# A change to a kernel

A Trainium2 kernel in Tile for eight cores. Each change is traced through the code before it is run; then its result is given, and at the end why.

## The inputs

From the reference program:

~~~python
D_MODEL = 1024
BATCH = 1
SEQ = 256
DEPTH = 2
GRID_W = 64
CTX_LEN = 256
LN_EPS = 1e-5
HEAD_DIM = 64
N_HEADS_A = D_MODEL // (2 * HEAD_DIM)
V_DIM = 2 * HEAD_DIM
QK_W = N_HEADS_A * 2 * HEAD_DIM
V_W = N_HEADS_A * V_DIM
ATTN_OUT = V_W
ATTN_SCALE = HEAD_DIM ** -0.5
Q_BLOCK = 128
ROPE_BASE = 10000.0
ROPE_AXIS_PAIRS = HEAD_DIM // 4
CHUNK = 128
SGU_GROUPS = 4
SGU_W = D_MODEL // 2
SGU_GC = SGU_W // SGU_GROUPS
AB_IN = 2 * QK_W + V_W + 2 * SGU_W
AB_OUT = ATTN_OUT + SGU_W
AB_SPLITS = [QK_W, 2 * QK_W, 2 * QK_W + V_W, 2 * QK_W + V_W + SGU_W]
POOL_WINDOWS = (2, 4, 8, 16)
N_POOL_GROUPS = len(POOL_WINDOWS)
POOL_W = D_MODEL
POOL_GC = POOL_W // N_POOL_GROUPS
P_HEADS = 8
N_KEYS = 128
N_EXPERTS = N_KEYS * N_KEYS
P_TOPK = 16
D_KEY = 256
D_KEY_HALF = D_KEY // 2
PEER_BLOCK = 128
kernel_name = 'hybrid_diffattn_sgu_pool_peer_trunk'
~~~

The reference program's inputs, by name, type and shape, before any split over the cores:

~~~text
x: bfloat16 [1, 256, 1024]
c: bfloat16 [1, 1024]
ctx: bfloat16 [1, 256, 1024]
c_ctx: bfloat16 [1024]
ada_w: bfloat16 [2, 1024, 6144]
ada_b: bfloat16 [2, 6144]
ln_g: bfloat16 [2, 2, 1024]
ln_b: bfloat16 [2, 2, 1024]
ab_w_in: bfloat16 [1, 1024, 4096]
ab_w_out: bfloat16 [1, 1536, 1024]
diff_lam: bfloat16 [1, 4, 64]
diff_norm_g: bfloat16 [1, 128]
sgu_ln_g: bfloat16 [1, 512]
sgu_ln_b: bfloat16 [1, 512]
sgu_w: bfloat16 [1, 4, 128, 128]
sgu_b: bfloat16 [1, 4, 128]
pool_w_in: bfloat16 [1, 1024, 1024]
pool_w_grp: bfloat16 [1, 4, 256, 256]
pool_scale: bfloat16 [1, 1024]
pool_w_out: bfloat16 [1, 1024, 1024]
peer_wq: bfloat16 [2, 1024, 2048]
peer_keys: bfloat16 [2, 8, 2, 128, 128]
peer_u: bfloat16 [2, 16384, 1024]
peer_v: bfloat16 [2, 16384, 1024]
~~~

## The kernel

This version passes the check below. Parts that the changes do not touch are left out, as marked.

~~~python
import contextlib
import math
import numpy as np
import ml_dtypes
import concourse.bass as bass
from concourse import mybir
import concourse.kernels.custom_comms.mesh as mesh
BF = mybir.dt.bfloat16
F32 = mybir.dt.float32
U16 = mybir.dt.uint16
ACT = mybir.ActivationFunctionType
ALU = mybir.AluOpType
AX = mybir.AxisListType
RG = [list(range(8))]
ALPHA = 4.0 ** 0.25
EPS = 1e-5
LAM_INIT = 0.8 - 0.6 * math.exp(0.0)
# ... lines 18 to 24 stand in the diff
    return {
        "sgu_w": (None, s4, None, None),
        "sgu_b": (None, s4, None),
        "sgu_ln_g": (None, s8),
        "sgu_ln_b": (None, s8),
        "pool_w_in": (None, None, s4),
        "pool_w_grp": (None, s4, None, "hbm"),
        "pool_scale": (None, s8),
        "pool_w_out": (None, s8, None),
# ... lines 34 to 38 left out
def _consts():
# ... lines 40 to 45 left out
    cosT = np.cos(ang).T[idx].astype(np.float32)
    sinT = np.sin(ang).T[idx].astype(np.float32)
# ... lines 48 to 54 left out
    for g, w in enumerate((2, 4, 8, 16)):
# ... lines 56 to 68 left out
def kernel(tc, ins, outs):
    nc = tc.nc
    dr = {k: nc.inline_tensor(np.ascontiguousarray(v), name="c_" + k) for k, v in _consts().items()}
    out = outs[0]
    pid = nc.sync.partition_id()
    V, T, S, G = nc.vector, nc.tensor, nc.scalar, nc.gpsimd
    with contextlib.ExitStack() as st:
# ... lines 76 to 85 left out
        def sb(shape, dt, name, tag=None):
            return P.tile(shape, dt, name=nm(name), tag=tag or name)
        def wk(shape, dt, tag):
            return W2.tile(shape, dt, name=nm(tag), tag=tag)
        def pu(shape, dt=F32):
            return PU.tile(shape, dt, name=nm("pu"), tag="U")
        def pv(shape, dt=F32):
            return PV.tile(shape, dt, name=nm("pv"), tag="V")
        def pt(shape, dt=BF):
            return PT.tile(shape, dt, name=nm("pt"), tag="T")
        def evac(o, i, k):
            if k % 2 == 0:
                V.tensor_copy(o, i)
            else:
                S.copy(o, i)
        hist = []
        SYNC = mybir.DependencyInfo(mybir.DependencyClass.Sync, mybir.DependencyReason.DATA)
        def ld(o, i, after=None, depth=0):
            d = nc.sync.dma_start(o, i).ins
            if after is not None:
                tc.add_manual_dep(d, after.name, SYNC, reason="paced load")
            n = 2
            for x in o.shape:
                n *= x
            if depth:
# ... lines 111 to 117 stand in the diff
            return d
        def bc(ap, n, ax):
            sh = list(ap.shape)
            sh.insert(ax, n)
            return ap.unsqueeze(ax).to_broadcast(sh)
        S.preload_act_table_set(GELU)
        craw = sb([128, 2, 8], BF, "craw")
        ld(craw[:, 0, :], ins["c"][0].rearrange("(p k) -> p k", p=128))
        ld(craw[:, 1, :], ins["c_ctx"][:].rearrange("(p k) -> p k", p=128))
        R2 = sb([128, 16384], BF, "early", "R2")
        R4 = sb([128, 16384], BF, "early2", "R4")
        adv = ins["ada_w"][:].rearrange("l (p k) n -> l p k n", p=128)
        A0a = R2[:, 0:2048].rearrange("p (k n) -> p k n", k=8)
        ld(A0a, adv[0, :, :, bass.ds(pid * 256, 256)])
        cA = sb([128, 128], BF, "cA")
        ld(cA[:], dr["cA"][:])
        ident = cA[:, 0:128]
        brA = sb([12, 128], BF, "brA")
        ld(brA[0:2, :], ins["ada_b"][0, bass.ds(pid * 256, 256)].rearrange("(m p) -> m p", p=128))
        xs = R2[:, 10240:12288].rearrange("p (b d) -> p b d", b=2)
        ld(xs, ins["x"][0].rearrange("(b p) d -> p b d", p=128))
        cs = R2[:, 12288:14336].rearrange("p (b d) -> p b d", b=2)
        ld(cs, ins["ctx"][0].rearrange("(b p) d -> p b d", p=128))
        ld(brA[2:6, :], ins["ada_b"][0, bass.ds(pid * 512 + 2048, 512)].rearrange("(m p) -> m p", p=128))
        ld(brA[6:12, :], ins["ada_b"][1, bass.ds(pid * 768, 768)].rearrange("(m p) -> m p", p=128))
        def tcols(rows, n, name):
            p = pt([128, n])
            T.transpose(p[:], rows, ident[0:n, 0:n])
            c = sb([128, n], F32, name)
            V.tensor_copy(c[:], p[:])
            return c
        wz = sb([128, 512], BF, "wz")
        V.memset(wz[:], 0.0)
        epst = sb([128, 1], F32, "epst")
        V.memset(epst[:], EPS)
        def warm(n):
# ... lines 154 to 160 stand in the diff
        sil = sb([128, 8, 2], BF, "sil")
        V.tensor_scalar(sil[:].rearrange("p k s -> p s k"), th[:], 0.5, None, ALU.mult)
        bA0 = tcols(brA[0:2, :], 2, "bA0")
        def ada(Aw, n, bias, ns, name):
            pm = pv([128, n, ns])
            for m in range(n):
                for k in range(8):
                    T.matmul(pm[:, m, :], Aw[:, k, m * 128:(m + 1) * 128], sil[:, k, 0:ns], start=(k == 0), stop=(k == 7))
            src = sb([128, n, ns], F32, name + "s")
            e = V.tensor_tensor(src[:], pm[:], bc(bias, ns, 2), ALU.add).ins
            M = sb([128, 8, n * ns], F32, name)
            mesh.tile_mesh_allgather_device(tc, M[:], src[:].rearrange("p m s -> p (m s)"), "R p m -> S p R m", replica_groups=RG)
            return M[:].rearrange("p r (m s) -> p (r m) s", s=ns), e
        M0a, ev = ada(A0a, 2, bA0[:], 2, "M0a")
        wv = ins["ab_w_in"][0].rearrange("(k p) n -> p k n", p=128)
        wsg = R2[:, 2048:3072].rearrange("p (k n) -> p k n", k=8)
        ld(wsg[:, :, 0:64], wv[:, :, bass.ds(pid * 64 + 3072, 64)], after=ev)
        ld(wsg[:, :, 64:128], wv[:, :, bass.ds(pid * 64 + 3584, 64)])
        win = R2[:, 3072:6144].rearrange("p (k s n) -> p k s n", k=8, s=3)
        for s in range(2):
            ld(win[:, :, s, :], wv[:, :, bass.ds(pid * 128 + s * 1024, 128)], depth=3)
        cB = sb([128, 128, 16], BF, "cB", "GT")[:].rearrange("p a b -> p (a b)")[:, 0:1280].bitcast(U16)
        ld(cB, dr["cB"][:], depth=3)
# ... lines 184 to 187 left out
        ld(win[:, :, 2, :], wv[:, :, bass.ds(pid * 128 + 2048, 128)], depth=3)
        lamr = sb([128, 4, 64], BF, "lamr")
        ld(lamr[:], ins["diff_lam"][0].partition_broadcast(128), depth=3)
        A0b = R2[:, 6144:10240].rearrange("p (k n) -> p k n", k=8)
        for h in range(4):
            ld(A0b[:, h * 2:h * 2 + 2], adv[0, :, h * 2:h * 2 + 2, bass.ds(pid * 512 + 2048, 512)], depth=3)
        sgw = sb([128, 128], BF, "sgw")
        ld(sgw[:], ins["sgu_w"][0, 0], depth=3)
        sgl = sb([128, 2, 64], BF, "sgl")
        ld(sgl[:, 0, :], ins["sgu_ln_g"][0].partition_broadcast(128), depth=3)
        ld(sgl[:, 1, :], ins["sgu_ln_b"][0].partition_broadcast(128), depth=3)
        brB = sb([67, 128], BF, "brB")
        ld(brB[0:32, :], ins["ln_g"][:].rearrange("l s (k p) -> (l s k) p", p=128), depth=3)
        ld(brB[32:64, :], ins["ln_b"][:].rearrange("l s (k p) -> (l s k) p", p=128), depth=3)
        ld(brB[64:65, :], ins["diff_norm_g"][:], depth=3)
        ld(brB[65:66, :], ins["sgu_b"][0], depth=3)
        ld(brB[66:67, :], ins["pool_scale"][:], depth=3)
# ... lines 205 to 219 stand in the diff
            ld(keys[l][:], ins["peer_keys"][l, 0].rearrange("h k d -> k h d"), depth=3)
# ... lines 221 to 236 stand in the diff
        pwi = R4[:, 6144:8192].rearrange("p (k n) -> p k n", k=8)
        for h in range(2):
# ... lines 239 to 281 stand in the diff
        sqj = sb([128, 128], F32, "sqj")
        pA = pv([128, 2, 128])
# ... lines 284 to 289 stand in the diff
                T.matmul(pqk[:, s, :], win[:, k, s, :], hx[:, k, :], start=(k == 0), stop=(k == 7))
        for b in range(2):
            S.activation(gA[:, b, 64:128], pA[:, b, 64:128], ACT.Gelu_apprx_tanh, accum_out=sst[:, b, 0:1])
            S.activation(gA[:, b, 0:64], pA[:, b, 0:64], ACT.Gelu_apprx_tanh)
            S.activation(sqj[:, 0:64], gA[:, b, 64:128], ACT.Square, accum_out=sst[:, b, 1:2])
        sall = sb([128, 8, 4], F32, "sall")
        mesh.tile_mesh_allgather_device(tc, sall[:], sst[:].rearrange("p b s -> p (b s)"), "R p m -> S p R m", replica_groups=RG)
        S.preload_act_table_set(LN_EXP)
        qk = gd_[:, 512:1024].rearrange("p (s n) -> p s n", s=2)
        S.copy(qk, pqk[:])
        pkc = pv([128, 256])
        for k in range(8):
            T.matmul(pkc[:], win[:, k, 1, :], hc[:, k, :], start=(k == 0), stop=(k == 7))
        prot = pu([128, 512])
        T.matmul(prot[:], rot, qk.rearrange("p s t -> p (s t)"), start=True, stop=True)
        kT = gd_[:, 1024:1536]
        S.copy(kT[:, 0:256], pkc[:])
        t1 = R4[:, 14336:15360].bitcast(F32).rearrange("p (s n) -> p s n", s=2)
        V.tensor_tensor(t1, pqk[:], bc(cosT, 2, 1), ALU.mult)
        t2 = R4[:, 15360:16384].bitcast(F32).rearrange("p (s n) -> p s n", s=2)
        V.tensor_tensor(t2, prot[:].rearrange("p (s t) -> p s t", s=2), bc(sinT, 2, 1), ALU.mult)
        qT = sb([128, 256], BF, "qT")
        V.tensor_tensor(qT[:], t1[:, 0, :], t2[:, 0, :], ALU.add)
        V.tensor_tensor(kT[:, 256:512], t1[:, 1, :], t2[:, 1, :], ALU.add)
        pvv = pt([128, 4, 128], F32)
        for j in range(4):
            src = hc if j < 2 else hx
            for k in range(8):
                T.matmul(pvv[:, j, :], src[:, k, (j % 2) * 128:(j % 2) * 128 + 128], win[:, k, 2, :], start=(k == 0), stop=(k == 7))
        lp = sb([128, 2, 64], F32, "lp")
        G.tensor_tensor(lp[:], lamr[:, 0:4:2, :], lamr[:, 1:4:2, :], ALU.mult)
        iotaE = sb([128, 128, 16], BF, "iotaE")
# ... lines 322 to 327 stand in the diff
        rst = sb([128, 2], F32, "rst")
# ... lines 329 to 354 stand in the diff
        bB = tcols(brB[:], 67, "bB")
# ... lines 356 to 416 stand in the diff
        def rscatter(o, i, stream):
            mesh.tile_mesh_einops_device(tc, o, i, reduce="R p S f -> S p f", op=ALU.add, replica_groups=RG, stream=stream)
        def out_half(chunks, gate, b, hook):
            pfv = pf[:, b].rearrange("p s k t -> p k s t")
            pys = []
            for hh in range(2):
                py = pv([128, 4, 128])
                for d4 in range(4):
                    for ci, (l, r) in enumerate(chunks):
                        T.matmul(py[:, d4, :], l(hh * 4 + d4), r, start=(ci == 0), stop=(ci == len(chunks) - 1))
                    if (hh, d4) == (1, 1):
                        hook()
                pyv = py[:].rearrange("p k (s t) -> p k s t", s=8)
                if hh == 0:
                    for kk in range(4):
                        S.activation(pfv[:, kk], pyv[:, kk], ACT.Identity, scale=gate[:, kk:kk + 1])
                else:
                    V.tensor_tensor(pfv[:, 4:8], pyv, gate[:, 4:8].unsqueeze(2).unsqueeze(3).to_broadcast([128, 4, 8, 16]), ALU.mult)
            rscatter(rs[:, b].rearrange("p k t -> p (k t)"), pf[:, b].rearrange("p s k t -> p s (k t)"), b)
        def out_full(chunks, gate):
            pfs = pf[:].rearrange("p b s k t -> p (b s k t)").rearrange("p (s b k t) -> p s b k t", s=8, b=2, k=8)
            pfv = pfs.rearrange("p s b k t -> p k b s t")
            for d2 in range(4):
                py = pv([128, 2, 256])
                for dd in range(2):
                    for ci, (l, r) in enumerate(chunks):
                        T.matmul(py[:, dd, :], l(d2 * 2 + dd), r, start=(ci == 0), stop=(ci == len(chunks) - 1))
                pyv = py[:].rearrange("p k (b s t) -> p k b s t", b=2, s=8)
                for dd in range(2):
                    k = d2 * 2 + dd
                    if d2 % 2 == 0:
                        S.activation(pfv[:, k], pyv[:, dd], ACT.Identity, scale=gate[:, k:k + 1])
                    else:
                        V.tensor_scalar(pfv[:, k], pyv[:, dd], gate[:, k:k + 1], None, ALU.mult)
            rscatter(rs[:].rearrange("p b k t -> p (b k t)"), pfs.rearrange("p s b k t -> p s (b k t)"), 0)
        zz = sb([128, 2, 2, 8, 16], F32, "zz")
        zc = sb([128, 2, 8, 16], F32, "zc")
        zA = sb([128, 2, 8, 16], F32, "zA")
        xg = sb([128, 2, 8, 16], F32, "xg")
        ho = sb([128, 2, 8, 16], BF, "ho")
        msb = sb([128, 2, 16], F32, "msb")
        rsd = sb([128, 2, 16], F32, "rsd")
        def bcv(ap, n):
            return ap.unsqueeze(1).unsqueeze(3).to_broadcast([128, n, 8, 16])
        def norm_a(res, lo, hi):
            sl = slice(lo, hi)
            n = hi - lo
            V.scalar_tensor_tensor(zz[:, 0, sl], res[:, sl], ALPHA, rs[:, sl], ALU.mult, ALU.add)
            S.activation(zz[:, 1, sl], zz[:, 0, sl], ACT.Square)
            s2 = wk([128, 2, 2, 16], F32, "s2")
            for q in range(2):
                V.tensor_reduce(s2[:, q, 0:n], zz[:, q, sl].rearrange("p b k t -> p b t k"), AX.X, ALU.add)
            pm = pt([128, 2, 2, 16], F32)
            T.matmul(pm[:, :, 0:n], ones[:], s2[:, :, 0:n], start=True, stop=True)
            return pm
        def norm_b(pm, lo, hi, A, B, o):
            sl = slice(lo, hi)
            n = hi - lo
            ms = msb[:, sl]
            V.tensor_copy(ms, pm[:, 0, 0:n])
            m2 = wk([128, 2, 16], F32, "m2")
            V.tensor_tensor(m2[:, 0:n], ms, ms, ALU.mult)
            V.tensor_tensor(m2[:, 0:n], pm[:, 1, 0:n], m2[:, 0:n], ALU.subtract)
            S.activation(rsd[:, sl], m2[:, 0:n], ACT.Ln, bias=epst[:])
            S.activation(rsd[:, sl], rsd[:, sl], ACT.Exp, scale=-0.5)
            sh = [128, n, 8, 16]
            rb = rsd[:, sl].unsqueeze(2).to_broadcast(sh)
# ... lines 484 to 490 stand in the diff
            return H
        def residual(gi, name):
            x = sb([128, 2, 8, 16], F32, name)
            rb = rsd[:].unsqueeze(2).to_broadcast([128, 2, 8, 16])
            G.tensor_tensor(xg[:], zc[:], bcv(lng[:, gi * 8:gi * 8 + 8], 2), ALU.mult)
# ... lines 496 to 510 stand in the diff
            for h in range(2):
# ... lines 512 to 518 stand in the diff
        p = pt([128, 8, 2, 16])
        for k in range(8):
            T.transpose(p[:, k].rearrange("p b t -> p (b t)"), xo32[:, k * 128:(k + 1) * 128], ident[0:32, 0:32])
# ... lines 522 to 528 stand in the diff
            for h in range(2):
                for k in range(8):
                    T.matmul(pq[:, h, :].rearrange("p (r t) -> p r t", r=8), wq[l][:, k, h * 128:h * 128 + 128], H[:, :, k, :], start=(k == 0), stop=(k == 7))
            q = wk([128, 2, 128], BF, "q")
            S.copy(q[:], pq[:])
            s = pv([128, 2, 128])
            for h in range(2):
                T.matmul(s[:, h, :], q[:, h, :], keysT[l][:, h, :], start=True, stop=True)
            return s
        def topk(s):
            tv = wk([128, 2, 16], F32, "tv")
            ti = wk([128, 2, 16], U16, "ti")
            tmp = wk([128, 2, 128], F32, "tmp")
# ... lines 542 to 547 left out
            cand = wk([128, 70], F32, "cand")
            X = wk([128, 70], F32, "X")
            Xe = X[:].bitcast(BF).rearrange("p (n w) -> p n w", w=2)
            Xi = X[:].bitcast(U16).rearrange("p (n w) -> p n w", w=2)
            pi = wk([128, 16], U16, "pi")
            for h in range(2):
                V.max_index(ti[:, h, 0:8], tv[:, h, 0:8], s[:, h, :])
            for (a0, a1, nb, o) in RECT:
                na = a1 - a0
                sh = [128, na, nb]
                V.tensor_tensor(cand[:, o:o + na * nb].rearrange("p (a b) -> p a b", b=nb),
                                tv[:, 0, a0:a1].unsqueeze(2).to_broadcast(sh), tv[:, 1, 0:nb].unsqueeze(1).to_broadcast(sh), ALU.add)
            nb0 = wk([128, 1], F32, "nb0")
            V.tensor_scalar(nb0[:], cand[:, 0:1], -1.0, None, ALU.mult)
            S.activation(Xe[:, :, 0], cand[:], ACT.Exp, bias=nb0[:])
            for h in range(2):
                V.max_index(ti[:, h, 8:16], tv[:, h, 8:16], tmp[:, h, :])
            t8 = wk([128, 2, 8], F32, "t8")
            c2 = wk([128, 70], F32, "c2")
            V.max(t8[:, 0, :], cand[:])
            V.tensor_scalar(pi[:], ti[:, 0, :], 128.0, 128.0, ALU.mult, ALU.add)
            V.match_replace(c2[:], t8[:, 0, :], cand[:], NEG)
            for (a0, a1, nb, o) in RECT:
                na = a1 - a0
                sh = [128, na, nb]
                V.tensor_tensor(Xi[:, o:o + na * nb, 1].rearrange("p (a b) -> p a b", b=nb),
                                pi[:, a0:a1].unsqueeze(2).to_broadcast(sh), ti[:, 1, 0:nb].unsqueeze(1).to_broadcast(sh), ALU.add)
            V.max(t8[:, 1, :], c2[:])
            Y = wk([128, 70], F32, "Y")
            V.scalar_tensor_tensor(Y[:], cand[:], t8[:, 1, 7:8], X[:], ALU.is_ge, ALU.mult)
            y16 = wk([128, 16], F32, "y16")
            Y2 = wk([128, 70], F32, "Y2")
# ... lines 580 to 584 left out
            ab = wk([128, 2, 16], U16, "ab")
            V.tensor_scalar(ab[:, 0, :], yi, 7, None, ALU.logical_shift_right)
            V.tensor_scalar(ab[:, 1, :], yi, 127, None, ALU.bitwise_and)
            Zg = wk([128, 1], F32, "Zg")
            V.tensor_reduce(Zg[:], ye, AX.X, ALU.add)
            PK = wk([128, 3, 16], BF, "PK")
            V.tensor_scalar(PK[:, 0, :], ab[:, 0, :], -1.0, None, ALU.add)
            V.tensor_copy(PK[:, 1, :], ab[:, 1, :])
            V.reciprocal(Zg[:], Zg[:])
            V.tensor_scalar(PK[:, 2, :], ye, Zg[:, 0:1], None, ALU.mult)
            return PK
        def send_picks(PK, b):
            pk = pt([48, 128])
            T.transpose(pk[:], PK[:].rearrange("p x k -> p (x k)"), ident)
            ss = wk([48, 128], BF, "ss")
            S.copy(ss[:], pk[:])
            sd = wk([128, 3, 16], BF, "sd")
            mesh.tile_mesh_alltoall_device(tc, sd[:], ss[:], "R (x k) (S t) -> S (R k) x t", sizes={"k": 16}, replica_groups=RG, stream=b)
            return sd
        def onehots(sd):
            Bo = sb([128, 128, 16], BF, "Bo")
            Ao = sb([128, 128, 16], BF, "Ao")
            sh = [128, 128, 16]
            V.tensor_tensor(Bo[:], iotaE[:], sd[:, 1, :].unsqueeze(1).to_broadcast(sh), ALU.is_equal)
            V.tensor_tensor(Ao[:], iotaE[:], sd[:, 0, :].unsqueeze(1).to_broadcast(sh), ALU.is_equal)
            V.tensor_tensor(Ao[:], Ao[:], sd[:, 2, :].unsqueeze(1).to_broadcast(sh), ALU.mult)
            return Ao, Bo
        def gates(Ao, Bo, b):
            GT = sb([128, 128, 16], BF, "GT")
            for t4 in range(4):
                pG = pv([128, 4, 128])
                for tt in range(4):
                    T.matmul(pG[:, tt, :], Bo[:, :, t4 * 4 + tt], Ao[:, :, t4 * 4 + tt], start=True, stop=True)
                S.copy(GT[:, :, t4 * 4:t4 * 4 + 4].rearrange("p i t -> p t i"), pG[:])
            Gd = wk([128, 8, 256], BF, "Gd")
            mesh.tile_mesh_alltoall_device(tc, Gd[:], GT[:].rearrange("p (S i) t -> p S (i t)", S=8), replica_groups=RG, stream=b)
            return Gd
        def weigh(act, Gd, b):
            for i4 in range(4):
                a = act[:, b, i4 * 4:i4 * 4 + 4, :].rearrange("p i (r t) -> p i r t", r=8)
# ... lines 625 to 631 stand in the diff
                b, i4 = divmod(c, 4)
                p = pu([128, 4, 128])
                for ii in range(4):
                    for k in range(8):
                        T.matmul(p[:, ii, :].rearrange("p (r t) -> p r t", r=8), uT[l][:, i4 * 4 + ii, k, :], H[b][:, :, k, :], start=(k == 0), stop=(k == 7))
                pend.append((p, b, i4))
            def ugelu(n):
                for _ in range(n):
                    p, b, i4 = pend.pop(0)
# ... lines 641 to 674 stand in the diff
            out_half([((lambda d, i=i: vS[l][:, i, d * 128:d * 128 + 128]), act[:, 1, i, :]) for i in range(16)], gate, 1, hook)
# ... lines 676 to 697 stand in the diff
                for k4 in range(4):
# ... lines 699 to 705 stand in the diff
                ld(u1[:, i], uview[1, :, i], after=w0 if i == 0 else None, depth=3)
            queue_u(1, u1)
            load_q(1)
            vS[1] = sb([128, 16, 1024], BF, "vS1", "R4")
            for i in range(6):
                ld(vS[1][:, i], vview[1, :, i], depth=3)
# ... lines 712 to 721 stand in the diff
        pm = norm_a(res, 1, 2)
        norm_b(pm, 1, 2, f1[0], f1[1], ho)
        H = gather("x2H")
        res = residual(1, "x2")
        F(2)
        Hk = sb([128, 2, 16, 128], BF, "Hk", "act")[:, 0].rearrange("p k (r b t) -> p (k r b t)", r=8, b=2).rearrange("p (k r b t) -> p k r b t", k=8, r=8, b=2)
        for b in range(2):
            src = H[:, :, b].rearrange("p r k t -> p k r t")
            hk = V.tensor_copy(Hk[:, 0:4, :, b, :], src[:, 0:4]).ins
            S.copy(Hk[:, 4:8, :, b, :], src[:, 4:8])
        load_v1(6, 10, hk)
        pz = pv([128, 2, 128])
        Hn = Hk.rearrange("p k r b t -> p k (r b t)")
        for a in range(2):
            for k in range(8):
                T.matmul(pz[:, a, :], Hn[:, k, a * 128:a * 128 + 128], Wc[:, k, :], start=(k == 0), stop=(k == 7))
        z2 = sb([128, 2, 128], BF, "z2")
        V.tensor_copy(z2[:], pz[:])
        pm2 = pv([128, 256])
        for a in range(2):
            T.matmul(pm2[:], z2[:, a, :], pmb[:, a, :], start=(a == 0), stop=(a == 1))
        mT = sb([128, 256], BF, "mT")
# ... lines 744 to 754 stand in the diff
        norm_b(pm, 1, 2, lng[:, 24:32], lnb[:, 24:32], ob)
        po_ = pt([128, 2, 128])
        for b in range(2):
            T.transpose(po_[:, b], ob[:, b].rearrange("p k t -> p (k t)"), ident)
        oc = sb([128, 2, 128], BF, "oc", "z2")
        V.tensor_copy(oc[:], po_[:])
        OA = sb([128, 8, 2, 8, 16], BF, "OA", "H")[:].rearrange("p r b k t -> p r b (k t)")
        mesh.tile_mesh_allgather_device(tc, OA.rearrange("p r b f -> p r (b f)"), oc[:].rearrange("p b f -> p (b f)"), "R p f -> S p R f", replica_groups=RG)
        ov = out[0].rearrange("(R b t) (k p) -> k t R b p", b=2, t=16, p=128)
        for k in range(8):
            nc.sync.dma_start(out=ov[k], in_=OA[k * 16:k * 16 + 16])
~~~

## The check

Each version is built for the chip and then run in the instruction-level simulator with its race detector on. The run must end, and the outputs must be finite and agree with the reference within bounds. A version can fail by a data race, a semaphore race, a deadlock, NaN or inf, wrong values, a read of memory that it has not written, or a refusal by the build. The simulator fills memory that was never written with NaN and refuses most reads of bytes that still belong to an earlier tile. Tile gives a tile its slot at its first write; tiles of one tag take their slots in the order in which the code first writes them, while other ready work may be reordered; a deadlock over slots is found when the kernel is built.

## Change 1, to the kernel above

~~~diff
--- before.py
+++ after.py
@@ -18,7 +18,6 @@
 NEG = -3.0e38
 LN_EXP = "natural_log_exp_and_others"
 GELU = "gelu_apprx_tanh_and_others"
-PACE = 1 << 20
 def input_shard_spec():
     s8 = ("core_a", "core_b", "hbm")
     s4 = ("core_a", "core_b")
@@ -111,7 +110,7 @@
                 acc = n
                 for (pd, pn) in reversed(hist):
                     acc += pn
-                    if acc > PACE:
+                    if acc > (depth << 18):
                         tc.add_manual_dep(d, pd.name, SYNC, reason="paced load")
                         break
             hist.append((d, n))
@@ -154,7 +153,7 @@
             p = pt([128, 512], F32)
             for _ in range(n):
                 T.matmul(p[:], wz[:, 0:128], wz[:], start=True, stop=True)
-        warm(9)
+        warm(12)
         th = sb([128, 2, 8], F32, "th")
         S.activation(th[:], craw[:], ACT.Tanh, scale=0.5)
         V.scalar_tensor_tensor(th[:], th[:], 1.0, craw[:], ALU.add, ALU.mult)
@@ -205,15 +204,10 @@
         uview = ins["peer_u"][:].rearrange("l (i p) d -> l p i d", p=128)
         vview = ins["peer_v"][:].rearrange("l (i p) d -> l p i d", p=128)
         R3 = sb([128, 16, 1024], BF, "R3")
-        for i in range(0, 4):
-            ld(R3[:, i], uview[0, :, i], depth=3)
         wo_ = sb([128, 128, 16], BF, "wo_", "Bo")[:].rearrange("p a b -> p (a b)")
         woa = wo_[:, 0:1024]
-        ld(woa, ins["ab_w_out"][0, bass.ds(pid * 128, 128), :], depth=3)
         wob = wo_[0:64, 1024:2048]
-        ld(wob, ins["ab_w_out"][0, bass.ds(pid * 64 + 1024, 64), :], depth=3)
         xo32 = sb([128, 128, 16], BF, "xo32", "Ao")[0:32].rearrange("p a b -> p (a b)")[:, 0:1024]
-        ld(xo32, ins["x"][0, bass.ds(pid * 32, 32), :], depth=3)
         keys, wq = [None, None], [None, None]
         def load_q(l):
             keys[l] = sb([128, 2, 128], BF, "keys%d" % l)
@@ -221,16 +215,14 @@
             wq[l] = sb([128, 8, 256], BF, "wq%d" % l, "wq")
             for h in range(2):
                 ld(wq[l][:, h * 4:h * 4 + 4], ins["peer_wq"][l].rearrange("(k p) n -> p k n", p=128)[:, h * 4:h * 4 + 4], depth=3)
-        for i in range(4, 10):
+        ld(woa, ins["ab_w_out"][0, bass.ds(pid * 128, 128), :], depth=3)
+        ld(wob, ins["ab_w_out"][0, bass.ds(pid * 64 + 1024, 64), :], depth=3)
+        ld(xo32, ins["x"][0, bass.ds(pid * 32, 32), :], depth=3)
+        for i in range(0, 6):
             ld(R3[:, i], uview[0, :, i], depth=3)
         load_q(0)
-        for i in range(10, 16):
+        for i in range(6, 16):
             ld(R3[:, i], uview[0, :, i], depth=3)
-        uT = [None, None]
-        vS = [None, None]
-        vS[0] = sb([128, 16, 1024], BF, "vS0", "R2")
-        for i in range(16):
-            ld(vS[0][:, i], vview[0, :, i], depth=3)
         A1 = R4[:, 0:6144].rearrange("p (k n) -> p k n", k=8)
         for h in range(4):
             ld(A1[:, h * 2:h * 2 + 2], adv[1, :, h * 2:h * 2 + 2, bass.ds(pid * 768, 768)], depth=3)
@@ -239,43 +231,49 @@
             ld(pwi[:, h * 4:h * 4 + 4], ins["pool_w_in"][0].rearrange("(k p) n -> p k n", p=128)[:, h * 4:h * 4 + 4], depth=3)
         pwg = sb([128, 2, 128], BF, "pwg")
         ld(pwg[:], ins["pool_w_grp"][0, 0].rearrange("(k p) n -> p k n", p=128), depth=3)
+        uT = [None, None]
+        vS = [None, None]
+        vS[0] = sb([128, 16, 1024], BF, "vS0", "R2")
         pwo = sb([128, 1024], BF, "pwo")
-        ld(pwo[:], ins["pool_w_out"][0], depth=3)
         pmb = sb([128, 2, 256], BF, "pmb")
-        ld(pmb[:], dr["pool"][bass.ds((pid // 2) * 256, 256), :].rearrange("(k p) n -> p k n", p=128), depth=3)
+        def load_v0(ev):
+            for i in range(16):
+                ld(vS[0][:, i], vview[0, :, i], after=ev if i == 0 else None, depth=4)
+            ld(pwo[:], ins["pool_w_out"][0], depth=2)
+            ld(pmb[:], dr["pool"][bass.ds((pid // 2) * 256, 256), :].rearrange("(k p) n -> p k n", p=128), depth=2)
         fill = []
-        def F(n):
+        def F(n, eng=None):
             for _ in range(min(n, len(fill))):
-                fill.pop(0)()
+                fill.pop(0)(eng)
         def queue_u(l, raw):
             uT[l] = sb([128, 16, 8, 128], BF, "uT_%d" % l, "uT")
-            def chunk(i):
+            def chunk(i, eng):
                 p = pt([128, 8, 128])
                 for k in range(8):
                     T.transpose(p[:, k, :], raw[:, i, k * 128:(k + 1) * 128], ident)
-                evac(uT[l][:, i, :, :], p[:], i)
-            fill.extend([(lambda i=i: chunk(i)) for i in range(16)])
+                evac(uT[l][:, i, :, :], p[:], i if eng is None else eng)
+            fill.extend([(lambda eng, i=i: chunk(i, eng)) for i in range(16)])
         queue_u(0, R3)
         sc1 = sb([128, 8, 2], F32, "sc1")
         hx = R4[:, 10240:12288].rearrange("p (k n) -> p k n", k=8)
         hc = R4[:, 12288:14336].rearrange("p (k n) -> p k n", k=8)
-        pts = []
-        for si, src in enumerate((xs, cs)):
-            for h in range(2):
-                p = (pt if (si, h) == (1, 1) else pu)([128, 4, 256], BF)
+        def xt(si, src, dst):
+            ps_ = []
+            for h in range(2):
+                p = pu([128, 4, 256], BF)
                 for k in range(4):
                     for b in range(2):
                         T.transpose(p[:, k, b * 128:(b + 1) * 128], src[:, b, (h * 4 + k) * 128:(h * 4 + k + 1) * 128], ident)
-                pts.append(p)
-        V.tensor_scalar(sc1[:], M0a[:, 8:16, :], 1.0, None, ALU.add)
-        for si, dst in enumerate((hx, hc)):
+                ps_.append(p)
+            if si == 0:
+                V.tensor_scalar(sc1[:], M0a[:, 8:16, :], 1.0, None, ALU.add)
             for h in range(2):
                 for k in range(h * 4, h * 4 + 4):
-                    p = pts[si * 2 + h]
                     if h == 0:
-                        V.tensor_scalar(dst[:, k, :], p[:, k % 4, :], sc1[:, k, si:si + 1], M0a[:, k, si:si + 1], ALU.mult, ALU.add)
+                        V.tensor_scalar(dst[:, k, :], ps_[h][:, k % 4, :], sc1[:, k, si:si + 1], M0a[:, k, si:si + 1], ALU.mult, ALU.add)
                     else:
-                        S.activation(dst[:, k, :], p[:, k % 4, :], ACT.Identity, bias=M0a[:, k, si:si + 1], scale=sc1[:, k, si:si + 1])
+                        S.activation(dst[:, k, :], ps_[h][:, k % 4, :], ACT.Identity, bias=M0a[:, k, si:si + 1], scale=sc1[:, k, si:si + 1])
+        xt(0, xs, hx)
         gd_ = wk([128, 8, 256], BF, "Gd")[:].rearrange("p a b -> p (a b)")
         gA = gd_[:, 0:512].bitcast(F32).rearrange("p (b n) -> p b n", b=2)
         sst = sb([128, 2, 2], F32, "sst")
@@ -284,6 +282,7 @@
         for b in range(2):
             for k in range(8):
                 T.matmul(pA[:, b, :], hx[:, k, b * 128:b * 128 + 128], wsg[:, k, :], start=(k == 0), stop=(k == 7))
+        xt(1, cs, hc)
         pqk = pv([128, 2, 256])
         for s in range(2):
             for k in range(8):
@@ -322,6 +321,15 @@
         G.tensor_copy(iotaE[:], bc(iota, 16, 2))
         ones = sb([128, 128], F32, "ones")
         G.memset(ones[:], 1.0 / 1024)
+        def fold(gi, sc, sh, name):
+            A = sb([128, 8], F32, name + "A")
+            B = sb([128, 8], F32, name + "B")
+            s1 = wk([128, 8], F32, "fs")
+            G.tensor_scalar(s1[:], sc, 1.0, None, ALU.add)
+            G.tensor_tensor(A[:], lng[:, gi * 8:gi * 8 + 8], s1[:], ALU.mult)
+            G.tensor_tensor(B[:], lnb[:, gi * 8:gi * 8 + 8], s1[:], ALU.mult)
+            G.tensor_tensor(B[:], B[:], sh, ALU.add)
+            return A[:], B[:]
         aoT = sb([128, 2, 8, 16], BF, "aoT")
         asc = sb([128, 8, 512], BF, "asc", "act")
         ssq = sb([128, 2], F32, "ssq")
@@ -329,26 +337,78 @@
         Z = sb([128, 2, 2], F32, "Z")
         mx = sb([128, 4], F32, "mx")
         rz = sb([128, 2, 2], F32, "rz")
-        for b in range(2):
-            for m in range(2):
-                pS = pu([128, 512])
-                T.matmul(pS[:], qT[m * 64:m * 64 + 64, b * 128:b * 128 + 128], kT[m * 64:m * 64 + 64, :], start=True, stop=True)
-                c = b * 2 + m
-                V.tensor_reduce(mx[:, c:c + 1], pS[:], AX.X, ALU.max)
-                V.tensor_scalar(mx[:, c:c + 1], mx[:, c:c + 1], -0.125, None, ALU.mult)
-                S.activation(asc[:, b * 4 + m], pS[:], ACT.Exp, bias=mx[:, c:c + 1], scale=0.125, accum_out=Z[:, b, m:m + 1])
-            if b == 0:
-                vv = gd_[:, 1536:2048].rearrange("p (s n) -> p s n", s=4)
-                ls = sb([128, 2], F32, "ls")
-                V.tensor_reduce(ls[:], lp[:], AX.X, ALU.add)
-                le = sb([128, 2], F32, "le")
-                S.activation(le[:], ls[:], ACT.Exp)
-                lam = sb([128, 1], F32, "lam")
-                V.scalar_tensor_tensor(lam[:], le[:, 0:1], LAM_INIT, le[:, 1:2], ALU.add, ALU.subtract)
-        S.copy(vv, pvv[:])
+        def score(b, m):
+            pS = pu([128, 512])
+            T.matmul(pS[:], qT[m * 64:m * 64 + 64, b * 128:b * 128 + 128], kT[m * 64:m * 64 + 64, :], start=True, stop=True)
+            c = b * 2 + m
+            V.tensor_reduce(mx[:, c:c + 1], pS[:], AX.X, ALU.max)
+            V.tensor_scalar(mx[:, c:c + 1], mx[:, c:c + 1], -0.125, None, ALU.mult)
+            S.activation(asc[:, c], pS[:], ACT.Exp, bias=mx[:, c:c + 1], scale=0.125, accum_out=Z[:, b, m:m + 1])
         sm = sb([128, 2, 2], F32, "sm")
         svr = sb([128, 2], F32, "svr")
         srs = sb([128, 2], F32, "srs")
+        ls = sb([128, 2], F32, "ls")
+        le = sb([128, 2], F32, "le")
+        lam = sb([128, 1], F32, "lam")
+        po = [None, None]
+        o32 = sb([128, 2, 2, 128], F32, "o32", "zz")
+        def pv_mm(b, m, eng):
+            c = b * 2 + m
+            if m == 0:
+                po[b] = pv([128, 2, 128])
+            pT = pt([128, 4, 128])
+            for jj in range(4):
+                T.transpose(pT[:, jj, :], asc[:, c, jj * 128:(jj + 1) * 128], ident)
+            aT = asc[:, 4 + c].rearrange("p (j n) -> p j n", j=4)
+            if eng == 0:
+                V.tensor_copy(aT, pT[:])
+            else:
+                S.copy(aT, pT[:])
+            for jj in range(4):
+                T.matmul(po[b][:, m, :], aT[:, jj, :], vv[:, jj, :], start=(jj == 0), stop=(jj == 3))
+        def combine(b):
+            V.reciprocal(rz[:, b], Z[:, b])
+            V.tensor_tensor(rz[:, b, 1:2], rz[:, b, 1:2], lam[:], ALU.mult)
+            V.tensor_scalar(o32[:, b, 1], po[b][:, 1, :], rz[:, b, 1:2], None, ALU.mult)
+            V.scalar_tensor_tensor(o32[:, b, 0], po[b][:, 0, :], rz[:, b, 0:1], o32[:, b, 1], ALU.mult, ALU.subtract)
+            S.activation(sqj[:], o32[:, b, 0], ACT.Square, accum_out=ssq[:, b:b + 1])
+            S.activation(rst[:, b:b + 1], ssq[:, b:b + 1], ACT.Ln, bias=epst[:], scale=1.0 / 128)
+            S.activation(rst[:, b:b + 1], rst[:, b:b + 1], ACT.Exp, scale=-0.5)
+        ao = sb([128, 2, 128], BF, "ao")
+        def att_out(b):
+            V.tensor_scalar(ao[:, b], o32[:, b, 0], rst[:, b:b + 1], None, ALU.mult)
+            pT = pt([128, 4, 2, 16])
+            T.transpose(pT[:].rearrange("p s b t -> p (s b t)"), ao[:, b], ident)
+            V.tensor_scalar(aoT[:].rearrange("p b s t -> p s b t")[:, b * 4:b * 4 + 4], pT[:], ng8[:, 0:1], None, ALU.mult)
+        score(0, 0)
+        vv = gd_[:, 1536:2048].rearrange("p (s n) -> p s n", s=4)
+        score(0, 1)
+        S.copy(vv, pvv[:])
+        V.tensor_reduce(ls[:], lp[:], AX.X, ALU.add)
+        S.activation(le[:], ls[:], ACT.Exp)
+        V.tensor_reduce(sm[:].rearrange("p b s -> p (b s)"), sall[:].rearrange("p r m -> p m r"), AX.X, ALU.add)
+        V.tensor_scalar(sm[:], sm[:], 1.0 / 512, None, ALU.mult)
+        V.tensor_tensor(svr[:], sm[:, :, 0], sm[:, :, 0], ALU.mult)
+        V.tensor_tensor(svr[:], sm[:, :, 1], svr[:], ALU.subtract)
+        S.activation(srs[:], svr[:], ACT.Ln, bias=epst[:])
+        S.activation(srs[:], srs[:], ACT.Exp, scale=-0.5)
+        score(1, 0)
+        score(1, 1)
+        V.scalar_tensor_tensor(lam[:], le[:, 0:1], LAM_INIT, le[:, 1:2], ALU.add, ALU.subtract)
+        vbs = []
+        for b in range(2):
+            vl = wk([128, 64], F32, "vl")
+            G.tensor_scalar(vl[:], gA[:, b, 64:128], sm[:, b, 0:1], srs[:, b:b + 1], ALU.subtract, ALU.mult)
+            G.tensor_tensor(vl[:], vl[:], sgl[:, 0, :], ALU.mult)
+            vb = wk([128, 64], BF, "vb")
+            G.tensor_tensor(vb[:], vl[:], sgl[:, 1, :], ALU.add)
+            vbs.append(vb)
+        pv_mm(0, 0, 0)
+        pv_mm(0, 1, 0)
+        p = pt([128, 128])
+        T.transpose(p[:], sgw[:], ident)
+        sgwT = sb([128, 128], BF, "sgwT")
+        S.copy(sgwT[:], p[:])
         bA = tcols(brA[:], 12, "bA")
         M0b_, _ = ada(A0b, 4, bA[:, 2:6], 1, "M0b")
         M0b = M0b_[:, :, 0]
@@ -356,61 +416,26 @@
         lng, lnb = bB[:, 0:32], bB[:, 32:64]
         ngc, sgb, psc = bB[:, 64:65], bB[:, 65:66], bB[:, 66:67]
         ng8 = sb([128, 1], F32, "ng8")
-        G.tensor_scalar(ng8[:], ngc, 1.0 - LAM_INIT, None, ALU.mult)
-        p = pt([128, 128])
-        T.transpose(p[:], sgw[:], ident)
-        sgwT = sb([128, 128], BF, "sgwT")
-        V.tensor_copy(sgwT[:], p[:])
-        po = pv([128, 2, 128])
+        V.tensor_scalar(ng8[:], ngc, 1.0 - LAM_INIT, None, ALU.mult)
+        f0 = fold(0, M0b[:, 16:24], M0b[:, 8:16], "f0")
         psg = pv([128, 2, 64])
-        ao = sb([128, 2, 128], BF, "ao")
-        pT2 = [None, None]
+        for b in range(2):
+            T.matmul(psg[:, b], sgwT[:], vbs[b][:], start=True, stop=True)
+        pv_mm(1, 0, 0)
+        combine(0)
         g = sb([128, 2, 64], BF, "g")
+        for b in range(2):
+            V.scalar_tensor_tensor(g[:, b], psg[:, b], sgb, gA[:, b, 0:64], ALU.add, ALU.mult)
+        pv_mm(1, 1, 1)
+        pg = pv([64, 8, 2, 16], BF)
+        for b in range(2):
+            T.transpose(pg[:, b * 4:b * 4 + 4].rearrange("p s b t -> p (s b t)"), g[:, b], ident)
+        combine(1)
+        warm(6)
         gT = sb([64, 2, 8, 16], BF, "gT")
-        def att_av(b):
-            e0, e1, a = asc[:, b * 4], asc[:, b * 4 + 1], asc[:, b * 4 + 2]
-            aT = asc[:, b * 4 + 3].rearrange("p (j n) -> p j n", j=4)
-            V.reciprocal(rz[:, b], Z[:, b])
-            V.tensor_tensor(rz[:, b, 1:2], rz[:, b, 1:2], lam[:], ALU.mult)
-            V.tensor_scalar(e1, e1, rz[:, b, 1:2], None, ALU.mult)
-            V.scalar_tensor_tensor(a, e0, rz[:, b, 0:1], e1, ALU.mult, ALU.subtract)
-            pT = pt([128, 4, 128])
-            for j in range(4):
-                T.transpose(pT[:, j, :], a[:, j * 128:(j + 1) * 128], ident)
-            S.copy(aT, pT[:])
-            for j in range(4):
-                T.matmul(po[:, b, :], aT[:, j, :], vv[:, j, :], start=(j == 0), stop=(j == 3))
-            S.activation(sqj[:], po[:, b, :], ACT.Square, accum_out=ssq[:, b:b + 1])
-            S.activation(rst[:, b:b + 1], ssq[:, b:b + 1], ACT.Ln, bias=epst[:], scale=1.0 / 128)
-            S.activation(rst[:, b:b + 1], rst[:, b:b + 1], ACT.Exp, scale=-0.5)
-        def att_out(b):
-            V.tensor_scalar(ao[:, b], po[:, b, :], rst[:, b:b + 1], None, ALU.mult)
-            pT = pt([128, 4, 2, 16])
-            T.transpose(pT[:].rearrange("p s b t -> p (s b t)"), ao[:, b], ident)
-            V.tensor_scalar(aoT[:].rearrange("p b s t -> p s b t")[:, b * 4:b * 4 + 4], pT[:], ng8[:, 0:1], None, ALU.mult)
-        att_av(0)
-        V.tensor_reduce(sm[:].rearrange("p b s -> p (b s)"), sall[:].rearrange("p r m -> p m r"), AX.X, ALU.add)
-        V.tensor_scalar(sm[:], sm[:], 1.0 / 512, None, ALU.mult)
-        V.tensor_tensor(svr[:], sm[:, :, 0], sm[:, :, 0], ALU.mult)
-        V.tensor_tensor(svr[:], sm[:, :, 1], svr[:], ALU.subtract)
-        S.activation(srs[:], svr[:], ACT.Ln, bias=epst[:])
-        S.activation(srs[:], srs[:], ACT.Exp, scale=-0.5)
-        att_av(1)
-        for b in range(2):
-            vl = wk([128, 64], F32, "vl")
-            G.tensor_scalar(vl[:], gA[:, b, 64:128], sm[:, b, 0:1], srs[:, b:b + 1], ALU.subtract, ALU.mult)
-            G.tensor_tensor(vl[:], vl[:], sgl[:, 0, :], ALU.mult)
-            vb = wk([128, 64], BF, "vb")
-            G.tensor_tensor(vb[:], vl[:], sgl[:, 1, :], ALU.add)
-            T.matmul(psg[:, b], sgwT[:], vb[:], start=True, stop=True)
+        for b in range(2):
+            S.copy(gT[:, b], pg[:, :, b])
         att_out(0)
-        for b in range(2):
-            V.scalar_tensor_tensor(g[:, b], psg[:, b], sgb, gA[:, b, 0:64], ALU.add, ALU.mult)
-        pg = pv([64, 8, 2, 16], BF)
-        for b in range(2):
-            T.transpose(pg[:, b * 4:b * 4 + 4].rearrange("p s b t -> p (s b t)"), g[:, b], ident)
-        for b in range(2):
-            S.copy(gT[:, b], pg[:, :, b])
         att_out(1)
         pf = sb([128, 2, 8, 8, 16], BF, "pf")
         rs = sb([128, 2, 8, 16], BF, "rs")
@@ -484,7 +509,7 @@
             V.tensor_tensor(zc[:, sl], zz[:, 0, sl], ms.unsqueeze(2).to_broadcast(sh), ALU.subtract)
             V.tensor_tensor(zA[:, sl], zc[:, sl], bcv(A, n), ALU.mult)
             V.tensor_tensor(zA[:, sl], zA[:, sl], rb, ALU.mult)
-            V.tensor_tensor(o[:, sl], zA[:, sl], bcv(B, n), ALU.add)
+            return V.tensor_tensor(o[:, sl], zA[:, sl], bcv(B, n), ALU.add).ins
         def gather(name):
             H = sb([128, 8, 2, 8, 16], BF, name, "H")
             mesh.tile_mesh_allgather_device(tc, H[:].rearrange("p r b k t -> p r (b k t)"), ho[:].rearrange("p b k t -> p (b k t)"), "R p f -> S p R f", replica_groups=RG, stream=2)
@@ -496,15 +521,6 @@
             G.tensor_tensor(xg[:], xg[:], rb, ALU.mult)
             G.tensor_tensor(x[:], xg[:], bcv(lnb[:, gi * 8:gi * 8 + 8], 2), ALU.add)
             return x
-        def fold(gi, sc, sh, name):
-            A = sb([128, 8], F32, name + "A")
-            B = sb([128, 8], F32, name + "B")
-            s1 = wk([128, 8], F32, "fs")
-            G.tensor_scalar(s1[:], sc, 1.0, None, ALU.add)
-            G.tensor_tensor(A[:], lng[:, gi * 8:gi * 8 + 8], s1[:], ALU.mult)
-            G.tensor_tensor(B[:], lnb[:, gi * 8:gi * 8 + 8], s1[:], ALU.mult)
-            G.tensor_tensor(B[:], B[:], sh, ALU.add)
-            return A[:], B[:]
         keysT = [None, None]
         def prep_keys(l):
             p = pt([128, 2, 128])
@@ -512,7 +528,6 @@
                 T.transpose(p[:, h, :], keys[l][:, h, :], ident)
             keysT[l] = sb([128, 2, 128], BF, "keysT%d" % l)
             V.tensor_copy(keysT[l][:], p[:])
-        f0 = fold(0, M0b[:, 16:24], M0b[:, 8:16], "f0")
         out_full([((lambda d: woa[:, d * 128:d * 128 + 128]), aoT[:].rearrange("p b s t -> p (b s t)")),
                   ((lambda d: wob[:, d * 128:d * 128 + 128]), gT[:].rearrange("p b s t -> p (b s t)"))], M0b[:, 0:8])
         xr = sb([128, 2, 8, 16], F32, "xr")
@@ -522,7 +537,7 @@
         V.tensor_copy(xr[:].rearrange("p b k t -> p k b t"), p[:])
         res = xr
         prep_keys(0)
-        F(4)
+        F(8)
         RECT = ((0, 2, 16, 0), (2, 8, 5, 32), (8, 16, 1, 62))
         def scores(l, H):
             pq = pv([128, 2, 128])
@@ -625,7 +640,7 @@
                 g = Gd[:].rearrange("p r (i t) -> p i r t", i=16)[:, i4 * 4:i4 * 4 + 4]
                 w = V.tensor_tensor(a, a, g, ALU.mult).ins
             return w
-        def peer(l, H, res, gate, mid, after_g):
+        def peer(l, H, res, gate, mid):
             act = sb([128, 2, 16, 128], BF, "actp", "act")
             pend = []
             def umm(c):
@@ -641,34 +656,36 @@
                     S.activation(act[:, b, i4 * 4:i4 * 4 + 4, :], p[:], ACT.Gelu_apprx_tanh)
             s0 = scores(l, H[0])
             s1 = scores(l, H[1])
-            F(16)
             PK0 = topk(s0)
-            for c in range(3):
-                umm(c)
+            umm(0)
+            umm(1)
             sd0 = send_picks(PK0, 0)
             PK1 = topk(s1)
+            umm(2)
             S.preload_act_table_set(GELU)
-            ugelu(3)
+            ugelu(1)
+            F(16, 1)
+            ugelu(2)
             umm(3)
+            ugelu(1)
+            sd1 = send_picks(PK1, 1)
             umm(4)
-            sd1 = send_picks(PK1, 1)
-            ugelu(2)
             Ao, Bo = onehots(sd0)
+            ugelu(1)
             umm(5)
             ugelu(1)
             Gd0 = gates(Ao, Bo, 0)
             umm(6)
             ugelu(1)
-            mid()
             Ao, Bo = onehots(sd1)
-            Gd1 = gates(Ao, Bo, 1)
             umm(7)
             ugelu(1)
+            Gd1 = gates(Ao, Bo, 1)
             S.preload_act_table_set(LN_EXP)
-            w0 = weigh(act, Gd0, 0)
-            after_g(w0)
+            weigh(act, Gd0, 0)
+            w1 = weigh(act, Gd1, 1)
+            mid(w1)
             out_half([((lambda d, i=i: vS[l][:, i, d * 128:d * 128 + 128]), act[:, 0, i, :]) for i in range(16)], gate, 0, lambda: None)
-            weigh(act, Gd1, 1)
             st = {}
             def hook():
                 st["pm"] = norm_a(res, 0, 1)
@@ -676,22 +693,23 @@
             return st["pm"]
         def mix_norm(res, f, gi, name, nf):
             pm = norm_a(res, 0, 2)
-            norm_b(pm, 0, 2, f[0], f[1], ho)
+            ev = norm_b(pm, 0, 2, f[0], f[1], ho)
             H = gather(name + "H")
             x = residual(gi, name)
-            F(nf)
+            nf(ev)
             return x, [H[:, :, 0], H[:, :, 1]]
-        res, H = mix_norm(res, f0, 0, "x1", 3)
         st2 = {}
-        def mid0():
+        def fill0(ev):
+            load_v0(ev)
             M1_, _ = ada(A1, 6, bA[:, 6:12], 1, "M1")
             M1 = st2["M1"] = M1_[:, :, 0]
+            F(3)
             wT = R4[:, 8192:10240].rearrange("p (c d) -> p c d", c=2)
             for c in range(2):
                 p = pt([128, 8, 128])
                 for k in range(8):
                     T.transpose(p[:, k, :], pwi[:, k, c * 128:c * 128 + 128], ident)
-                S.copy(wT[:, c, :], p[:].rearrange("p k d -> p (k d)"))
+                evac(wT[:, c, :], p[:].rearrange("p k d -> p (k d)"), c)
             Wc = st2["Wc"] = sb([128, 8, 128], BF, "Wc")
             for hh in range(2):
                 p = pt([128, 4, 128], F32)
@@ -699,7 +717,10 @@
                     k = hh * 4 + k4
                     for c in range(2):
                         T.matmul(p[:, k4, :], wT[:, c, k * 128:k * 128 + 128], pwg[:, c, :], start=(c == 0), stop=(c == 1))
-                S.copy(Wc[:, hh * 4:hh * 4 + 4, :], p[:])
+                evac(Wc[:, hh * 4:hh * 4 + 4, :], p[:], hh)
+            st2["f1"] = fold(1, M1[:, 8:16], M1[:, 0:8], "f1")
+            st2["f2"] = fold(2, M1[:, 32:40], M1[:, 24:32], "f2")
+        res, H = mix_norm(res, f0, 0, "x1", fill0)
         def load_u1(w0):
             u1 = sb([128, 16, 1024], BF, "u1", "R3")
             for i in range(16):
@@ -712,10 +733,8 @@
         def load_v1(lo, hi, after):
             for i in range(lo, hi):
                 ld(vS[1][:, i], vview[1, :, i], after=after if i == lo else None, depth=3)
-        pm = peer(0, H, res, M0b[:, 24:32], mid0, load_u1)
-        M1, Wc = st2["M1"], st2["Wc"]
-        f1 = fold(1, M1[:, 8:16], M1[:, 0:8], "f1")
-        f2 = fold(2, M1[:, 32:40], M1[:, 24:32], "f2")
+        pm = peer(0, H, res, M0b[:, 24:32], load_u1)
+        M1, Wc, f1, f2 = st2["M1"], st2["Wc"], st2["f1"], st2["f2"]
         norm_b(pm, 0, 1, f1[0], f1[1], ho)
         F(4)
         prep_keys(1)
@@ -744,11 +763,10 @@
         V.tensor_scalar(mT[:], pm2[:], psc, None, ALU.mult)
         out_full([((lambda d: pwo[:, d * 128:d * 128 + 128]), mT[:])], M1[:, 16:24])
         F(5)
-        res, H = mix_norm(res, f2, 2, "x1", 2)
+        res, H = mix_norm(res, f2, 2, "x1", lambda ev: (load_v1(10, 16, ev), F(4)))
         def nothing(*a):
             pass
-        load_v1(10, 16, None)
-        pm = peer(1, H, res, M1[:, 40:48], nothing, nothing)
+        pm = peer(1, H, res, M1[:, 40:48], nothing)
         ob = ho
         norm_b(pm, 0, 1, lng[:, 24:32], lnb[:, 24:32], ob)
         pm = norm_a(res, 1, 2)
~~~

### Trace

1. The hunks, in order.
 - `PACE` goes; the pacing limit becomes `depth << 18`.
 - `warm(9)` becomes `warm(12)` (PT tag "T").
 - Loads into `R3`, `wo_`, `xo32` change order; the `vS[0]` loads leave this place.
 - `load_v0(ev)` is new (tag "R2", `pwo`, `pmb`). `F` takes an engine. `xt` replaces the four-tile transpose (tag "U").
 - `xt(1, cs, hc)` moves behind `pA`. `fold` moves up.
 - Attention is rewritten as `score`, `pv_mm`, `combine`, `att_out` (tags "U", "V", "T"; `asc`; `o32` on tag "zz").
 - The SGU block is reordered. `norm_b` returns an instruction.
 - `F(4)` becomes `F(8)` before layer 0.
 - `peer` loses its leading `F(16)` and gets `F(16, 1)` later; `mid` takes `w1`.
 - `mid0` becomes `fill0` with `F(3)`, run from `mix_norm`. Folds `f1` and `f2` move there. The `load_v1(10, 16)` call moves into the `mix_norm` of layer 1.

2. Pacing. `depth=3` gives 786432 bytes and `depth=4` gives 1048576. An A1 piece is 128·2·768·2 = 393216 bytes. A manual dependency only points to an earlier load in `hist`, so no backward edge arises. Closed by `for (pd, pn) in reversed(hist)`.

3. Does `vS[0]` on "R2" overwrite `xs`, `cs`, `win` or `A0b` too early? `sb(...)` gives no slot by itself; the first write is in `load_v0`, called from `fill0` after `norm_b`. The last readers of the early R2 tile are the `win` matmuls and `ada(A0b, ...)`, all written earlier. Closed by `ev = norm_b(...)` preceding `nf(ev)`.

4. `xt`. `sc1` is written when `si == 0`, before its readers, and `xt(1)` uses it later. Each call uses two U tiles of 4·256·2 = 2048 bytes, one bank each, and reads them in the same call. `hc` is written before `pkc` and `pvv` read it. Closed.

5. `asc` indices. `score` writes `asc[:, c]` for c = 0..3, with `Z[:, b, m]`. `pv_mm` writes `asc[:, 4 + c]`, which is 4..7. The last trip, b=1 and m=1, uses 3 and 7 of 8. `vv` is bound and copied from `pvv` before the first `pv_mm`. `ng8` is bound before `att_out(0)`, and `lng`, `lnb` before `fold(0, ...)`. `lam` is written before `combine(0)`. `o32` and `zz` are both 512 fp32 per partition, and `zz` is first written in `norm_a`, after `att_out(1)`. Closed.

6. Can the V tag deadlock? First writes run `po[0]`, the M0b product, `psg`, `po[1]`, `pg`. Even with two slots, `po[1]` waits only on `combine(0)` or the `g` operations. `combine(0)` needs `po[0]`, `Z`, `lam`, and `g` needs `psg`, `sgb`, `gA`; none needs `po[1]`. The pool sizes stand in lines left out, but no cycle appears. Two live `vb` tiles: the matmul on `vbs[0]` does not depend on `vbs[1]`, so one slot would also free itself. Closed.

7. New operands. `fold` on GpSimd reads `bB` and `M0b`, both SBUF tiles (`tcols` copies to `c`; `ada` gathers into `M`). The PSUM reads in `combine` and `g` are on VectorE with one PSUM tensor each; the Trainium skill's PSUM page allows one PSUM tensor input per VectorE instruction. `o32[:, b, 1]` is in SBUF. Closed.

8. U tags in `peer`. `pend` holds c = 0, 1, 2 before the first `ugelu(1)`, then never three again. The passing order also held three (`for c in range(3)`). No added pressure there.

9. Who writes `uT[0]` before `umm` reads it? `queue_u(0, R3)` puts 16 closures in `fill`; closure i writes only `uT[l][:, i, :, :]`. The old `peer` ran `F(16)` before any `umm`, emptying the list. In the new code the calls before `peer(0, ...)` are:
 - `F(8)` after `prep_keys(0)`: chunks 0 to 7.
 - `F(3)` in `fill0`: chunks 8, 9, 10.
No other printed call drains the list before `peer(0, ...)`. The total is 11, so chunks 11 to 15 remain.

10. The trips of `umm` ahead of `F(16, 1)`, from `b, i4 = divmod(c, 4)` and `uT[l][:, i4 * 4 + ii, k, :]`:
 - `umm(0)`: i4 = 0, chunks 0 to 3, written.
 - `umm(1)`: i4 = 1, chunks 4 to 7, written.
 - `umm(2)`: i4 = 2, chunks 8, 9, 10 and 11. Chunk 11 is not written.
After `umm(2)` come `ugelu(1)` and only then `F(16, 1)`, whose first closure writes chunk 11.

11. Could the scheduler put the chunk-11 write first? Dependencies come from the order in which the code traces accesses. The read in `umm(2)` is traced first, so the later `evac` into `uT[l][:, 11]` is a write after a read and waits for that matmul. Reordering of ready work cannot turn the edge round.

12. Could left-out lines run the missing closure? The lines left out after `F` is defined are two short stretches inside `topk`, among top-16 selection work. `topk(s0)` and `topk(s1)` both stand before `umm(2)`, so a hidden `F` there would matter, but nothing printed shows one, and the verdict rests on the printed calls.

13. Does an earlier tile leave bytes in that place? `uT_0` is the first printed tile of tag "uT", and only its closures write it. Chunk 11 of it covers 8·128 bf16 per partition that no printed line has written before `umm(2)`. The matmul takes these as the stationary operand with ii = 3, over k = 0..7, so `p[:, 3, :]` is built from unwritten memory.

14. Layer 1, for comparison. After `queue_u(1, u1)`, the calls `F(4)`, `F(2)`, `F(5)` and `F(4)` give 15 chunks, 0 to 14. `umm(2)` needs up to 11, and `umm(3)`, needing 12 to 15, follows `F(16, 1)`. Layer 1 is covered; only layer 0 is one chunk short.

15. Remaining places. `load_u1(w1)` writes `u1` on "R3" and `vS[1]` on "R4". The R3 readers end with `F(16, 1)`, and the R4 readers (`A1`, `pwi`, `wT`) end in `fill0`. `load_v1(10, 16, ev)` precedes the second `peer`. `f1` and `f2` are written in `fill0` before use. Closed.

16. Weighing. One fault was found, and it holds on every schedule: layer 0 has 11 of the 12 chunks that `umm(0)` to `umm(2)` read. The first event is the read of `uT_0` chunk 11, which was never written. The NaN fill would carry on into `act` through the Gelu, so NaN is the close alternative symptom, but the unwritten read comes first. The forecast is a failure by a read of unwritten memory.

Verdict before the run: it reads memory that it has not written, or goes out of bounds (chance of passing: 4 in 100).

### Result

The version read memory that it had not written, or went out of bounds.

~~~text
concourse.bass_interp.WorkerFailure: Worker process crashed during simulation: 1 (exit code 1), 2 (exit code 1), 3 (exit code 1), 4 (exit code 1), 5 (exit code 1), 6 (exit code 1), 7 (exit code 1), 8 (exit code 1)
Worker 1 raised RuntimeError: Attempt to read data for sbuf tensor uT_0_30_243 (id: 32) accessed memory that's uninitialized
(The other workers' errors are in this exception's `raised`, and on stderr.)
~~~

## Trying a fix

Steps 9 and 10 found this fault. The message's `uT_0_30_243` is the tile `uT_0`: `F(8)` and `F(3)` write chunks 0 to 10, while `umm(2)` reads chunk 11. All 8 workers crashed; worker 1 names this tile. One more chunk in `fill0` supplies it.

~~~diff
--- before.py
+++ after.py
@@ -704,5 +704,5 @@
             M1_, _ = ada(A1, 6, bA[:, 6:12], 1, "M1")
             M1 = st2["M1"] = M1_[:, :, 0]
-            F(3)
+            F(4)
             wT = R4[:, 8192:10240].rearrange("p (c d) -> p c d", c=2)
             for c in range(2):
~~~

`F(8)` and `F(4)` write chunks 0 to 11, exactly what `umm(0)` to `umm(2)` read; `F(16, 1)` writes 12 to 15 before `umm(3)`. Layer 1 already has 15 chunks. The extra chunk uses one T tile that is copied out at once, and its `R3` load is traced earlier. The main risk is a fault in later code that the crash hid, such as the earlier gather of `M1` or the moved loads. Chance of passing: 86 in 100.

The patched version passed the check.

The pass confirms that one chunk more cures the fault; the patched version was not run on a chip. The rest of the change stays. The patch gives up only the place of chunk 11, whose transposes and copy now come in `fill0` instead of in `F(16, 1)`. `F(9)` after `prep_keys(0)` would be another place for the extra chunk; no run tested that.

## Why change 1 failed

The deciding rule comes from code and message together: a slice must be written before the matmul reads it, and the checker refuses an unwritten read. In the kernel before the change, `F(16)` ahead of `topk(s0)` emptied the list before any `umm`. A chip would be harmed too: the matmul would take whatever SBUF held as stationary weights, giving wrong activations in layer 0 (not run).

The trace in hindsight. The forecast was right. Steps 9, 10 and 11 decided it and hold; the last of them shut out rescue by the scheduler. Step 14's count for layer 1 recounts correctly, and the patched version's pass agrees.

Step 2 says too much in one sentence: a manual dependency can also point to a compute instruction through `after=`, as `load_v0(ev)` does, but `ev` is traced earlier, so its conclusion stands.

Step 6 rested on pool sizes in left-out lines, and step 12 on the left-out lines in `topk`. The failing result settles step 12, since a hidden `F` there would have written chunk 11; the failing version was also built and reached the simulator, which settles step 6's deadlock doubt, and the patched version's pass agrees. Step 16 left NaN as a close alternative; the message shows that the unwritten read was met first.

To carry over. When a change splits or delays a queue of deferred writers, count the closures run before each consumer and compare with the highest slice that consumer reads, once per layer.
